# A change to a kernel

A Trainium2 kernel in raw Bass. Each change is traced through the code before it is run; then its result is given, and at the end why.

## The inputs

From the reference program:

~~~python
D_MODEL = 1024
BATCH = 1
SEQ = 1024
DEPTH = 1
DEC_BATCH = 8
DEC_SEQ = 4
PAST_LEN = 1024
PAGE_SIZE = 128
N_HEADS = 8
HEAD_DIM = 64
N_KV_HEADS = 2
GROUP = N_HEADS // N_KV_HEADS
NSA_WIDTH = N_HEADS * HEAD_DIM
KV_WIDTH = N_KV_HEADS * HEAD_DIM
CMP_LEN = 32
CMP_STRIDE = 16
CMP_HIDDEN = 128
SLC_BLK = 64
TOP_N = 16
WINDOW = 512
Q_BLOCK = 128
ROPE_THETA = 10000.0
ATTN_SCALE = HEAD_DIM ** -0.5
FORCE_BONUS = 1e4
NEG_INF = -1e30
GMLP_WIDTH = 512
GMLP_GROUPS = 8
GMLP_GROUP_DIM = GMLP_WIDTH // GMLP_GROUPS
GMLP_CHUNK = 128
N_MEM = 256
CROSS_HEADS = 4
CROSS_HEAD_DIM = D_MODEL // CROSS_HEADS
CROSS_SCALE = CROSS_HEAD_DIM ** -0.5
D_FF = -(-8 * D_MODEL // (3 * 256)) * 256
NORM_EPS = 1e-6
IN_SIZES = (NSA_WIDTH, KV_WIDTH, KV_WIDTH, KV_WIDTH, KV_WIDTH, KV_WIDTH, KV_WIDTH, N_HEADS * 3,
            GMLP_WIDTH, GMLP_WIDTH, D_MODEL, D_MODEL)
IN_WIDTH = sum(IN_SIZES)
IN_SPLITS = tuple(sum(IN_SIZES[:i + 1]) for i in range(len(IN_SIZES) - 1))
~~~

The reference program's inputs, by name, type and shape:

~~~text
x_prompt: float32 [1, 1024, 1024]
x_sample: float32 [8, 4, 1024]
mem_prompt: float32 [1, 256, 1024]
cache_cmp_k: float32 [1, 80, 128, 2, 64]
cache_cmp_v: float32 [1, 80, 128, 2, 64]
cache_slc_k: float32 [1, 80, 128, 2, 64]
cache_slc_v: float32 [1, 80, 128, 2, 64]
page_table: int32 [8, 8]
state_win_k: float32 [1, 8, 512, 2, 64]
state_win_v: float32 [1, 8, 512, 2, 64]
cache_mem_k: float32 [1, 8, 256, 4, 256]
cache_mem_v: float32 [1, 8, 256, 4, 256]
g_mix: float32 [1, 1024]
w_in: float32 [1, 1024, 4376]
cmp_pe: float32 [1, 2, 32, 64]
cmp_w1: float32 [1, 2, 32, 64, 128]
cmp_w2: float32 [1, 2, 128, 64]
gmlp_ln_g: float32 [1, 512]
gmlp_ln_b: float32 [1, 512]
gmlp_ws: float32 [1, 8, 128, 128]
gmlp_bs: float32 [1, 8, 128]
w_branch_a: float32 [1, 512, 1024]
w_branch_b: float32 [1, 512, 1024]
w_out: float32 [1, 1024, 1024]
g_cross: float32 [1, 1024]
g_mem: float32 [1, 1024]
w_cq: float32 [1, 1024, 1024]
w_ck: float32 [1, 1024, 1024]
w_cv: float32 [1, 1024, 1024]
w_co: float32 [1, 1024, 1024]
g_ffn: float32 [1, 1024]
w_gate: float32 [1, 1024, 2816]
w_up: float32 [1, 1024, 2816]
w_down: float32 [1, 2816, 1024]
g_final: float32 [1024]
~~~

## The kernel

This version passes the check below. Parts that the changes do not touch are left out, as marked.

~~~python
from contextlib import ExitStack
import numpy as np
import concourse.bass as bass
from concourse import mybir
# ... lines 5 to 10 stand in the diff
D = 1024
KD = D // P
NP = 1024
NB = 8
NS = 4
TS = NB * NS
T = NP + TS
NT = NP // P
CH = 3
C = T // CH
HD = 64
G = 4
CMP = 63
SRC = NB + 1
PAIRS = 512
PAGES = 8
N_POOL = 80
WIN = 512
NM = 256
FF = 2816
KF = FF // P
EPS = 1e-6
NEG = -1e30
# ... lines 34 to 87 left out
class Chain:
    def __init__(self, eng, sem):
        self.eng, self.sem, self.n = eng, sem, 0
    def __call__(self, ins):
        self.n += 1
        ins.then_inc(self.sem, 1)
        self.eng.wait_ge(self.sem, self.n)
class Stream:
    def __init__(self, sem, name, tiles, sets, loads=1):
        self.tiles, self.sets, self.loads = tiles, sets, loads
        self.w_in = [sem(f"{name}_w{s}") for s in range(2)]
        self.done = sem(f"{name}_done")
        self.freed = sem(f"{name}_freed")
    def load(self, sp, copies):
        with sp.Fori(0, self.tiles // 2) as it:
            for s in range(2):
                sp.wait_ge(self.done, 6 * it + 3 * s + 3)
                for dst, src in copies(2 * it + s, s):
                    sp.dma_start(dst, src).then_inc(self.w_in[s], 16)
    def multiply(self, pe, groups):
        pe.sem_inc(self.done, 6)
        with pe.Fori(0, self.tiles // 2) as it:
            for s in range(2):
                pe.wait_ge(self.w_in[s], 16 * self.loads * it + 16 * self.loads)
                for c in range(CH):
                    pe.wait_ge(self.freed, 6 * it + 3 * s + c + 1)
                    for out, terms in groups((3 * s + c) % self.sets, s, c):
                        for j, (lhsT, rhs) in enumerate(terms):
                            last = pe.matmul(out, lhsT, rhs, start=j == 0, stop=j == len(terms) - 1)
                    last.then_inc(self.done, 1)
    def take(self, eng, use):
        eng.sem_inc(self.freed, self.sets)
        with eng.Fori(0, self.tiles // 2) as it:
            for s in range(2):
# ... lines 122 to 127 stand in the diff
    with ExitStack() as top, nc.allow_non_contiguous_dma(reason="small tables"):
        taken = []
        def sem(name):
            taken.append(nc.alloc_semaphore(name))
            return taken[-1]
        def clear_semaphores():
            nc.clear_and_free_semaphores(taken)
            nc.all_engine_barrier()
            taken.clear()
        def sb(ctx, name, shape, dt=F32):
            return ctx.enter_context(nc.sbuf_tensor(name, shape, dt))
# ... lines 139 to 185 stand in the diff
        tp = banks(ctx, 4)
        const_in, ones_set = sem("const_in"), sem("ones_set")
        x_in = [sem(f"x_in{s}") for s in range(3)]
        turned = [sem(f"x_turned{h}") for h in range(2)]
        taken = [sem(f"x_taken{h}") for h in range(2)]
        with nc.Block() as block:
            @block.sync
            def _(sp):
                sp.dma_start(ident[:], i["c_ident"]).then_inc(const_in, 16)
                sp.dma_start(xin[0:TS, 2, :], i["x_sample"].rearrange("b s d -> (b s) d")).then_inc(x_in[2], 16)
                with sp.Fori(0, NT // 2) as it:
                    for s in range(2):
                        sp.wait_ge(turned[1], 2 * it + s + 1)
                        sp.dma_start(xin[:, s, :], i["x_prompt"][0, bass.ds((2 * it + s) * P, P), :]).then_inc(x_in[s], 16)
            @block.gpsimd
            def _(pool):
                pool.memset(ones[:], 1.0).then_inc(ones_set, 1)
            def turn(pe, h, s, rows, src):
                for k in range(4):
                    last = pe.transpose(tp[2 * h + s][:, k * P:k * P + rows], src[:, (4 * h + k) * P:(4 * h + k + 1) * P],
                                        ident[0:rows, 0:rows])
                last.then_inc(turned[h], 1)
            @block.tensor
            def _(pe):
                pe.wait_ge(const_in, 16 * 6)
                pe.sem_inc(turned[0], 2)
                pe.sem_inc(turned[1], 2)
# ... lines 213 to 219 left out
                for h in range(2):
                    pe.wait_ge(taken[h], NT + 1)
                    turn(pe, h, 0, TS, xin[0:TS, 2, :])
            def take(eng, h, copy):
                eng.sem_inc(taken[h], 2)
# ... lines 225 to 229 left out
                eng.wait_ge(turned[h], NT + 3)
# ... lines 231 to 233 left out
            def _(act):
                for n, name in enumerate(("g_mix", "g_cross", "g_mem", "g_ffn")):
                    act.dma_start(gains[:, n, :], i[name][0].rearrange("(k p) -> p k", p=P)).then_inc(const_in, 16)
                act.dma_start(gains[:, 4, :], i["g_final"].rearrange("(k p) -> p k", p=P)).then_inc(const_in, 16)
                take(act, 0, act.copy)
            @block.vector
            def _(dve):
                take(dve, 1, dve.tensor_copy)
def norm(nc, name, sem, sb, banks, src, dst, width, chunks, gains, g, ones):
    n = width // chunks
    with ExitStack() as ctx:
        sq = sb(ctx, f"{name}_sq", [P, 2, KD, n])
        part = sb(ctx, f"{name}_part", [P, chunks, n])
        std = sb(ctx, f"{name}_std", [P, chunks, n])
        ps = banks(ctx, chunks)
        squared, summed, spread, rooted, chain = (sem(f"{name}_{x}") for x in ("squared", "summed", "spread", "rooted", "chain"))
        with nc.Block() as block:
            @block.scalar
            def _(act):
                for c in range(chunks):
                    if c >= 2:
                        act.wait_ge(summed, c - 1)
                    act.square(sq[:, c % 2], src[:, 0:KD, c * n:(c + 1) * n]).then_inc(squared, 1)
                for c in range(chunks):
                    act.wait_ge(chain, c + 1)
                    act.sqrt(std[:, c], std[:, c]).then_inc(rooted, 1)
            @block.tensor
            def _(pe):
                for c in range(chunks):
                    pe.wait_ge(summed, c + 1)
                    pe.matmul(ps[c][:, 0:n], ones[:], part[:, c], start=True, stop=True).then_inc(spread, 1)
            @block.vector
            def _(dve):
                for c in range(chunks):
                    dve.wait_ge(squared, c + 1)
                    dve.tensor_reduce(part[:, c], sq[:, c % 2].rearrange("p k t -> p t k"), X, ALU.add).then_inc(summed, 1)
                ch = Chain(dve, chain)
                for c in range(chunks):
                    dve.wait_ge(spread, c + 1)
                    ch(dve.tensor_scalar(std[:, c], ps[c][:, 0:n], 1.0 / D, EPS, ALU.mult, ALU.add))
                for c in range(chunks):
                    dve.wait_ge(rooted, c + 1)
                    ch(dve.reciprocal(part[:, c], std[:, c]))
# ... lines 277 to 282 stand in the diff
        slots = sb(ctx, "in_w", [P, 4, KD, P])
        ps = banks(ctx, 6)
        parts = [(Stream(sem, "q", 4, 6, loads=2), qk, ACT.Copy, 0), (Stream(sem, "kv", 6, 6), qk[:, 4:10], ACT.Copy, 2),
                 (Stream(sem, "uv", 8, 6), uv, ACT.Gelu_apprx_tanh, 0)]
        def q_load(n, s):
            return [(slots[:, s, :, HD * h:HD * h + HD], w[:, :, bass.ds(n * HD + G * HD * h, HD)]) for h in range(2)]
        with nc.Block() as block:
            @block.sync
            def _(sp):
                parts[0][0].load(sp, q_load)
                parts[1][0].load(sp, lambda n, s: [(slots[:, 2 + s], w[:, :, bass.ds(4 * P + n * P, P)])])
                sp.wait_ge(parts[0][0].done, 6 + 3 * 4)
                parts[2][0].load(sp, lambda n, s: [(slots[:, s], w[:, :, bass.ds(U_COL + n * P, P)])])
            @block.tensor
            def _(pe):
                for n, (st, _, _, slot) in enumerate(parts):
                    if n:
                        before = parts[n - 1][0]
                        pe.wait_ge(before.freed, before.sets + 3 * before.tiles)
                    st.multiply(pe, lambda b, s, c: [(ps[b][:, 0:C], [(slots[:, slot + s, k, :], hT[:, k, cols(c)]) for k in range(KD)])])
            @block.scalar
            def _(act):
                for st, dst, func, _ in parts:
                    st.take(act, lambda n, b, c: act.activation(dst[:, bass.ds(n, 1), cols(c)].rearrange("p a t -> p (a t)"),
                                                                ps[b][:, 0:C], func))
ROPED = (0, 1, 2, 3, 4, 6, 8)
def rope(nc, i, sem, sb, banks, qk):
    with ExitStack() as ctx:
# ... lines 311 to 314 left out
        ps = banks(ctx, 2)
        table_in, rotated, done, sin_done = sem("table_in"), sem("rotated"), sem("roped"), sem("rope_sin")
        cos_done = sem("rope_cos")
        units = [(tile, c) for tile in ROPED for c in range(CH)]
        with nc.Block() as block:
            @block.sync
            def _(sp):
                for dst, name in ((cos, "c_cos"), (sin, "c_sin"), (rot, "c_rot")):
                    sp.dma_start(dst[:], i[name]).then_inc(table_in, 16)
            @block.tensor
            def _(pe):
                pe.wait_ge(table_in, 48)
                for u, (tile, c) in enumerate(units):
                    if u >= 2:
                        pe.wait_ge(sin_done, u - 1)
                    pe.matmul(ps[u % 2][:, 0:C], rot[:], qk[:, tile, cols(c)], start=True, stop=True).then_inc(rotated, 1)
            @block.gpsimd
            def _(pool):
                pool.wait_ge(table_in, 48)
                for u, (tile, c) in enumerate(units):
                    if u >= 2:
                        pool.wait_ge(done, u - 1)
                    pool.tensor_tensor(t[:, u % 2, 1], qk[:, tile, cols(c)], cos[:, cols(c)], ALU.mult).then_inc(cos_done, 1)
# ... lines 338 to 349 left out
def rows_and_gmlp(nc, i, o, sem, sb, banks, hT, qk, uv, vtok, gates, ident):
    with ExitStack() as ctx:
# ... lines 352 to 367 left out
        ps = banks(ctx, 8)
        loaded, lane0, lane_in, ws_turned, ws_kept = sem("gm_loaded"), sem("lane0"), sem("lane_in"), sem("ws_turned"), sem("ws_kept")
        a_full, b_full, v_full, s_full = (sem(f"rw_{x}_full") for x in "abvs")
        copied, v_kept, v_rooted, var_ready, chain, vn_ready, s_used = (
# ... lines 372 to 376 left out
        after = []
# ... lines 378 to 382 left out
        def at(t):
            return slice(t * P, t * P + rows(t))
        with nc.Block() as block:
# ... lines 386 to 403 left out
            def _(pool):
# ... lines 405 to 408 left out
                for t in range(NT + 1):
# ... lines 410 to 412 left out
                    for n, name in enumerate(("cmp_k", "cmp_v", "slc_k", "slc_v", "win_k", "win_v")):
                        if t < NT:
                            if n >= 4 and t < 4:
                                continue
                            dst = o[f"new_{name}_p"][0, 0].rearrange(flat)
                            r0 = t * P - (WIN if n >= 4 else 0)
                            dst = dst[r0:r0 + P]
                        elif n < 4:
                            dst = o[f"new_{name}_s"][0].rearrange("b s h d -> (b s) (h d)")
                        else:
                            dst = o[f"new_{name}_s"][0, :, WIN - NS:WIN].rearrange("b s h d -> b s (h d)")
# ... lines 424 to 487 left out
            def _(dve):
                ch = Chain(dve, chain)
# ... lines 490 to 543 left out
        ps = banks(ctx, 8)
        loaded, table_in, chain = sem("cmp_loaded"), sem("cmp_table"), sem("cmp_chain")
# ... lines 546 to 548 left out
        summed, bias_sum, bias_kept, gelu_done, out_done = (sem(f"cmp_{x}") for x in ("summed", "bsum", "bias", "gelu", "out"))
        rest_kept = sem("cmp_rest")
        halves = [(0, 5), (5, SRC)]
# ... lines 552 to 571 left out
            def _(sp):
                sp.dma_start(table[:], i["page_table"].rearrange("(o b) j -> o (b j)", o=1)).then_inc(table_in, 16)
                for k in range(2):
                    sp.dma_start(w1[:, k], i["cmp_w1"][0, k].rearrange("(j a) d f -> (a d) j f", a=2)).then_inc(loaded, 16)
                    sp.dma_start(pe_in[:, k], i["cmp_pe"][0, k].rearrange("(j a) d -> (a d) j", a=2)).then_inc(loaded, 16)
                sp.dma_start(w2[:], i["cmp_w2"][0].rearrange("k f d -> f k d")).then_inc(loaded, 16)
                gather(sp, 0)
            @block.gpsimd
            def _(pool):
                gather(pool, 1)
# ... lines 582 to 664 left out
            def _(act):
                keep(act, 0, act.copy)
            @block.vector
            def _(dve):
                keep(dve, 1, dve.tensor_copy)
                dve.wait_ge(out_done, 2)
                for n in range(3):
                    b0, b1 = 4 * n, min(4 * n + 4, SRC)
                    dve.tensor_copy(cv[:, b0:b1, :].rearrange("p b c -> p (b c)"), ps[n][0:CMP, 0:(b1 - b0) * P])
# ... lines 674 to 688 left out
        ps = banks(ctx, 4)
# ... lines 690 to 693 left out
        pv, chain, out_turned, out_kept = sem("at_pv"), sem("at_chain"), sem("at_out_turned"), sem("at_out_kept")
        units = [(t, None, None, "cmp") if n < 0 else (t, n // 4, n // 2 % 2, ("sel", "win")[n % 2])
                 for t in range(NT) for n in range(-1, 16)]
# ... lines 697 to 713 left out
            def _(sp):
                for dst, name in ((diag, "c_diag"), (far, "c_far"), (seen, "c_seen"), (hidden, "c_hidden")):
                    sp.dma_start(dst[:], i[name]).then_inc(loaded, 16)
# ... lines 717 to 877 left out
def attend_sample(nc, i, o, sem, sb, banks, qk, uv, gates, ck, cv, oT, ident):
# ... lines 879 to 881 left out
    with ExitStack() as ctx:
# ... lines 883 to 905 left out
        chain, ready, expd, cmp_p, probs_ready, summed, small_mm = (sem(f"sa_{x}") for x in ("chain", "ready", "exp", "cmp_p", "probs", "summed", "mm"))
        small_kept = sem("sa_small_kept")
        per = 12 + 1 + 4
        def gather(eng, q):
            eng.wait_ge(table_in, 16)
            for grp in range(2):
                for v, (pool, state) in enumerate((("cache_slc_k", "state_win_k"), ("cache_slc_v", "state_win_v"))):
                    pages = i[pool][0].rearrange("g p h d -> g p (h d)")
                    for bb in range(4):
# ... lines 915 to 923 left out
                        with eng.Fori(0, PAGES // 2) as j:
                            at = eng.value_load(table[0:1, bass.ds(2 * j + (b * PAGES + q), 1)], min_val=0, max_val=N_POOL - 1)
# ... lines 926 to 929 left out
        with nc.Block() as block:
            @block.sync
            def _(sp):
                sp.dma_start(table[:], i["page_table"].rearrange("(o b) j -> o (b j)", o=1)).then_inc(table_in, 16)
                for dst, name in ((same, "c_same"), (shared, "c_shared"), (new, "c_new"), (old, "c_old"), (row_of, "c_row_of"),
                                  (hg, "c_hg"), (block_no, "c_block")):
                    src = i[name].rearrange("p x j -> p (x j)") if name == "c_hg" else i[name]
# ... lines 937 to 941 left out
            def _(pool):
                pool.memset(q_rows[:], 0.0).then_inc(zeroed, 1)
                gather(pool, 1)
# ... lines 945 to 948 left out
            def _(pe):
# ... lines 950 to 954 left out
                def turn_keys(b):
                    grp, bb = b // 4, b % 4
                    load = 8 * grp + bb
# ... lines 958 to 985 left out
                for grp in range(2):
# ... lines 987 to 1010 left out
                    for b in range(b0, b0 + 4):
                        load = 8 * grp + 4 + b % 4
# ... lines 1013 to 1015 left out
                        terms = [(v[:, j], pT[:, j, r]) for j in range(12)]
# ... lines 1017 to 1021 left out
            def keep(eng, copy, which, grp, ns):
                for n in ns:
# ... lines 1024 to 1027 left out
                    src = tp[n % 2]
# ... lines 1029 to 1056 left out
            def _(dve):
                ch = Chain(dve, chain)
# ... lines 1059 to 1064 left out
                for grp in range(2):
# ... lines 1066 to 1097 left out
                    dve.tensor_scalar(probs[:, PW:PC], probs[:, PW:PC], one[:, 11:12], small[:, 1, 2:3], ALU.mult, ALU.mult).then_inc(probs_ready, 1)
# ... lines 1099 to 1104 left out
def merge(nc, i, sem, sb, banks, hT, oT, uv, qk):
# ... lines 1106 to 1108 left out
    with ExitStack() as ctx:
        slots = sb(ctx, "mg_w", [P, 2, 24, P])
        free = uv[:, 4:8, :].rearrange("p a t -> p (a t)")
        sg = free[:, 0:4 * C].rearrange("p (b m t) -> p b m t", b=2, m=2)
        prod = free[:, 4 * C:8 * C].rearrange("p (b m t) -> p b m t", b=2, m=2)
        ps = banks(ctx, 8)
        st = Stream(sem, "mg", 8, 2, loads=5)
        gated, chain = sem("mg_gated"), sem("mg_chain")
        with nc.Block() as block:
            @block.sync
            def _(sp):
                st.load(sp, lambda n, s: [
                    (slots[:, s, 0:8], w[:, :, bass.ds(GA_COL + n * P, P)]),
                    (slots[:, s, 8:16], w[:, :, bass.ds(GB_COL + n * P, P)]),
                    (slots[0:HD, s, 16:20], wa[0, :, :, bass.ds(n * P, P)]),
                    (slots[HD:P, s, 16:20], wa[1, :, :, bass.ds(n * P, P)]),
                    (slots[:, s, 20:24], wb[:, :, bass.ds(n * P, P)])])
            @block.tensor
            def _(pe):
                st.multiply(pe, lambda b, s, c: [
                    (ps[4 * b][:, 0:C], [(slots[:, s, k], hT[:, k, cols(c)]) for k in range(8)]),
                    (ps[4 * b + 1][:, 0:C], [(slots[:, s, 8 + k], hT[:, k, cols(c)]) for k in range(8)]),
                    (ps[4 * b + 2][:, 0:C], [(slots[:, s, 16 + k], oT[:, k, cols(c)]) for k in range(4)]),
                    (ps[4 * b + 3][:, 0:C], [(slots[:, s, 20 + k], uv[:, k, cols(c)]) for k in range(4)])])
            @block.scalar
            def _(act):
                with act.Fori(0, 4) as it:
                    for j in range(6):
                        act.wait_ge(st.done, 6 * it + j + 7)
                        act.wait_ge(chain, 18 * it + 3 * j + 3)
                        for m in range(2):
                            last = act.activation(sg[:, j % 2, m], ps[4 * (j % 2) + m][:, 0:C], ACT.Sigmoid)
                        last.then_inc(gated, 1)
            @block.vector
            def _(dve):
                dve.sem_inc(st.freed, 2)
                dve.sem_inc(chain, 6)
                with dve.Fori(0, 4) as it:
                    for j in range(6):
                        b = j % 2
                        dve.wait_ge(gated, 6 * it + j + 1)
                        dve.wait_ge(chain, 18 * it + 3 * j + 3)
                        dve.tensor_tensor(prod[:, b, 0], sg[:, b, 0], ps[4 * b + 2][:, 0:C], ALU.mult).then_inc(chain, 1)
                        dve.tensor_tensor(prod[:, b, 1], sg[:, b, 1], ps[4 * b + 3][:, 0:C], ALU.mult).then_inc(chain, 1)
                        dve.wait_ge(chain, 18 * it + 3 * j + 8)
# ... lines 1154 to 1225 stand in the diff
        hmT = sb(outer, "hmT", [P, KD, NM])
        with ExitStack() as ctx:
            rows = sb(ctx, "mem_rows", [P, 2, D])
            tp = banks(ctx, 4)
            mem_in, turned = sem("mem_in"), sem("mem_turned")
            with nc.Block() as block:
                @block.sync
                def _(sp):
                    sp.dma_start(rows[:], i["mem_prompt"][0].rearrange("(m p) c -> p m c", p=P)).then_inc(mem_in, 16)
                @block.tensor
                def _(pe):
                    pe.wait_ge(mem_in, 16)
                    for m in range(2):
                        for h in range(2):
                            for k in range(4):
                                last = pe.transpose(tp[2 * m + h][:, k * P:(k + 1) * P], rows[:, m, (4 * h + k) * P:(4 * h + k + 1) * P], ident[:])
                            last.then_inc(turned, 1)
                @block.vector
                def _(dve):
                    for m in range(2):
                        for h in range(2):
                            dve.wait_ge(turned, 2 * m + h + 1)
                            dve.tensor_copy(memT[:, 4 * h:4 * h + 4, m * P:(m + 1) * P], tp[2 * m + h][:].rearrange("p (k c) -> p k c", k=4))
        norm(nc, "mem", sem, sb, banks, memT, hmT, NM, 1, gains, g, ones)
        with ExitStack() as ctx:
            slots = sb(ctx, "mem_w", [P, 2, KD, 512])
            rows = memT[:].rearrange("p k m -> p (k m)").rearrange("p (m c) -> p m c", m=2)
            ps = banks(ctx, 4)
            w_in = [sem(f"mem_w{s}") for s in range(2)]
            done, kept, turned, row_kept, stored = (sem(f"mkv_{x}") for x in ("done", "kept", "turned", "rows", "stored"))
            with nc.Block() as block:
                @block.sync
                def _(sp):
                    for n in range(4):
                        if n >= 2:
                            sp.wait_ge(done, (4, 8)[n - 2])
                        w = i[("w_ck", "w_cv")[n // 2]][0].rearrange("(k p) n -> p k n", p=P)
                        sp.dma_start(slots[:, n % 2], w[:, :, (n % 2) * 512:(n % 2) * 512 + 512]).then_inc(w_in[n % 2], 16)
                    for n, (src, name) in enumerate(((rows, "new_mem_k_p"), (mv, "new_mem_v_p"))):
                        sp.wait_ge(row_kept, 4 * n + 4)
                        sp.dma_start(o[name][0, 0].rearrange("(m p) h d -> p m (h d)", p=P), src[:]).then_inc(stored, 16)
                    sp.wait_ge(stored, 32)
                @block.tensor
                def _(pe):
                    for n in range(8):
                        pe.wait_ge(w_in[n // 4], 16)
# ... lines 1272 to 1276 left out
                        last.then_inc(done, 1)
# ... lines 1278 to 1295 left out
                def _(act):
                    for n in range(8):
                        act.wait_ge(done, n + 1)
                        act.copy(mkT[:, n, :], ps[n % 2][:, 0:NM]).then_inc(kept, 1)
                @block.vector
                def _(dve):
                    for u in range(8):
                        dve.wait_ge(turned, u + 1)
                        if u < 4:
                            dst = rows[:, u // 2, 512 * (u % 2):512 * (u % 2) + 512]
                        else:
                            dst = mv[:, u % 2, 512 * (u // 2 - 2):512 * (u // 2 - 2) + 512]
                        dve.tensor_copy(dst, ps[2 + u % 2][:]).then_inc(row_kept, 1)
CSCALE = (D // 4) ** -0.5
def cross_prompt(nc, sem, sb, banks, uv, qk, mkT, mv, ident):
    with ExitStack() as ctx:
# ... lines 1312 to 1316 left out
        ps = banks(ctx, 6)
        q_in, score, peak, expd, normed, pt, pt_kept, pv, out_kept, chain = (
# ... lines 1319 to 1321 left out
            def _(pool):
                with pool.Fori(0, NT // 2) as it:
                    for s in range(2):
                        pool.wait_ge(score, 8 * it + 4 * s + 4)
                        pool.tensor_copy(qt[:, s], uv[:, :, bass.ds((2 * it + s) * P, P)]).then_inc(q_in, 1)
# ... lines 1327 to 1389 left out
def cross_sample(nc, i, sem, sb, banks, uv, qk, ident):
    with ExitStack() as ctx:
# ... lines 1392 to 1400 left out
        zeroed, q_ready, keys, score, peak, expd, normed, pt, pt_kept, pv, chain = (
# ... lines 1402 to 1404 left out
        loads = [(name, 4 * grp + b) for grp in range(2) for name in ("cache_mem_k", "cache_mem_v") for b in range(4)]
        with nc.Block() as block:
# ... lines 1407 to 1417 left out
            def _(pool):
                pool.memset(q_rows[:], 0.0).then_inc(zeroed, 1)
            @block.tensor
            def _(pe):
                pe.wait_ge(q_ready, KD)
                for grp in range(2):
# ... lines 1424 to 1446 left out
                    for bb in range(4):
# ... lines 1448 to 1450 left out
                        for k in range(KD):
                            r = 32 * bb + NS * (k // 2)
                            at = k * TS + NS * b
# ... lines 1454 to 1467 left out
            def _(act):
                for grp in keep(act, act.copy, 1):
                    act.wait_ge(peak, grp + 1)
                    act.activation(probs[:, grp], sc[grp][:, 0:NM], ACT.Exp, bias=one[:, grp, 0:1], scale=CSCALE,
                                   accum_out=one[:, grp, 1:2]).then_inc(expd, 1)
# ... lines 1473 to 1517 left out
            def _(act):
                keep(act, 0, act.copy)
            @block.vector
            def _(dve):
                keep(dve, 1, dve.tensor_copy)
# ... lines 1523 to 1552 left out
~~~

## The check

Each version is built for the chip and then run in the instruction-level simulator with its race detector on. The run must end, and the outputs must be finite and agree with the reference within bounds. A version can fail by a data race, a semaphore race, a deadlock, NaN or inf, wrong values, a read of memory that it has not written, or a refusal by the build. The simulator fills memory that was never written with NaN and refuses most reads of bytes that still belong to an earlier tile.

## Change 1, to the kernel above

~~~diff
--- before.py
+++ after.py
@@ -5,6 +5,7 @@
 ALU = mybir.AluOpType
 ACT = mybir.ActivationFunctionType
 F32 = mybir.dt.float32
+F32R = mybir.dt.float32r
 I32 = mybir.dt.int32
 X = mybir.AxisListType.X
 P = 128
@@ -122,6 +123,62 @@
                 for c in range(CH):
                     eng.wait_ge(self.done, 6 * it + 3 * s + c + 7)
                     use(2 * it + s, (3 * s + c) % self.sets, c).then_inc(self.freed, 1)
+class SplitStream:
+    def __init__(self, sb, sem, ctx, name, depth, sets):
+        self.sets = sets
+        self.raw = sb(ctx, f"{name}_raw", [P, 2, depth, P])
+        self.w_hi = sb(ctx, f"{name}_w_hi", [P, 2, depth, P], F32R)
+        self.w_lo = sb(ctx, f"{name}_w_lo", [P, 2, depth, P], F32R)
+        self.w_in = [sem(f"{name}_w{s}") for s in range(2)]
+        self.rounded, self.split, self.passed, self.done, self.freed = (
+            sem(f"{name}_{x}") for x in ("rounded", "split", "passed", "done", "freed"))
+    def load(self, sp, first, tiles, copies):
+        with sp.Fori(0, tiles // 2) as it:
+            for s in range(2):
+                sp.wait_ge(self.split, 2 * it + (first + s + 1))
+                for dst, src in copies(2 * it + s, self.raw[:, s]):
+                    sp.dma_start(dst, src).then_inc(self.w_in[s], 16)
+    def start_split(self, pool):
+        pool.sem_inc(self.split, 2)
+    def split_weights(self, pool, first, tiles, depth):
+        with pool.Fori(0, tiles // 2) as it:
+            for s in range(2):
+                raw, hi, lo = (x[:, s, 0:depth] for x in (self.raw, self.w_hi, self.w_lo))
+                pool.wait_ge(self.w_in[s], 32 * it + (16 * first + 32))
+                pool.wait_ge(self.done, 6 * it + (3 * first + 3 * s + 3))
+                pool.sem_inc(self.passed, 1)
+                pool.tensor_copy(hi, raw).then_inc(self.rounded, 1)
+                pool.wait_ge(self.rounded, 2 * it + (first + s + 1))
+                pool.sem_inc(self.passed, 1)
+                pool.tensor_tensor(lo, raw, hi.bitcast(F32), ALU.subtract).then_inc(self.split, 1)
+    def start_multiply(self, pe):
+        pe.sem_inc(self.done, 6)
+    def multiply(self, pe, first, tiles, groups, ready=None):
+        with pe.Fori(0, tiles // 2) as it:
+            for s in range(2):
+                pe.wait_ge(self.split, 2 * it + (first + s + 3))
+                for c in range(CH):
+                    if ready is not None:
+                        pe.wait_ge(ready, c + 1)
+                    pe.wait_ge(self.freed, 6 * it + (3 * first + 3 * s + c + 1))
+                    for out, k0, terms in groups((3 * s + c) % self.sets, c):
+                        for k, (x_hi, x_lo) in enumerate(terms):
+                            hi, lo = self.w_hi[:, s, k0 + k, :], self.w_lo[:, s, k0 + k, :]
+                            pe.matmul(out, hi, x_hi, start=k == 0, stop=False)
+                            pe.matmul(out, hi, x_lo, start=False, stop=False)
+                            last = pe.matmul(out, lo, x_hi, start=False, stop=k == len(terms) - 1)
+                    last.then_inc(self.done, 1)
+    def start_take(self, eng):
+        eng.sem_inc(self.freed, self.sets)
+    def take(self, eng, first, tiles, use):
+        with eng.Fori(0, tiles // 2) as it:
+            for s in range(2):
+                for c in range(CH):
+                    eng.wait_ge(self.done, 6 * it + (3 * first + 3 * s + c + 7))
+                    use(2 * it + s, (3 * s + c) % self.sets, c).then_inc(self.freed, 1)
+def halves(raw, src, depth):
+    h = depth // 2
+    return [(raw[:, 0:h], src[:, 0:h]), (raw[:, h:depth], src[:, h:depth])]
 def cols(c):
     return slice(c * C, c * C + C)
 def build(nc, i, o):
@@ -139,47 +196,55 @@
         def banks(ctx, n):
             return [ctx.enter_context(nc.psum_tensor(f"bank{k}_{nc.next_id()}", [P, 512], F32)) for k in range(n)]
         xT = sb(top, "xT", [P, KD, T])
-        hT = sb(top, "hT", [P, KD, T])
         ident = sb(top, "ident", [P, P])
         ones = sb(top, "ones", [P, P])
         gains = sb(top, "gains", [P, 5, KD])
         G_MIX, G_CROSS, G_MEM, G_FFN, G_FINAL = range(5)
+        def halved(ctx, name):
+            return sb(ctx, f"{name}_hi", [P, KD, T], F32R), sb(ctx, f"{name}_lo", [P, KD, T], F32R)
         load_x(nc, i, sem, sb, banks, xT, ident, ones, gains)
-        norm(nc, "mix", sem, sb, banks, xT, hT, T, CH, gains, G_MIX, ones)
         with ExitStack() as mid:
             qk = sb(mid, "qk", [P, 10, T])
-            uv = sb(mid, "uv", [P, 8, T])
-            with ExitStack() as att:
-                vtok = sb(att, "vtok", [P, NT, 2, P])
-                gates = sb(att, "gates", [P, NT + 1, 24])
+            with ExitStack() as mix:
+                hT = sb(mix, "hT", [P, KD, T])
+                norm(nc, "mix", sem, sb, banks, xT, hT, T, CH, gains, G_MIX, ones)
+                uv = sb(mix, "uv", [P, 8, T])
+                vtok = sb(mix, "vtok", [P, NT, 2, P])
+                gates = sb(mix, "gates", [P, NT + 1, 24])
                 project(nc, i, sem, sb, banks, hT, qk, uv)
                 rope(nc, i, sem, sb, banks, qk)
                 rows_and_gmlp(nc, i, o, sem, sb, banks, hT, qk, uv, vtok, gates, ident)
-                ck = sb(att, "ck", [P, SRC, CMP])
-                cv = sb(att, "cv", [CMP, SRC, P])
-                compress(nc, i, o, sem, sb, banks, uv, ck, cv, ident)
-                oT = sb(att, "oT", [P, G, T])
-                attend_prompt(nc, i, sem, sb, banks, qk, vtok, gates, ck, cv, oT, ident)
-                attend_sample(nc, i, o, sem, sb, banks, qk, uv, gates, ck, cv, oT, ident)
-                clear_semaphores()
-                merge(nc, i, sem, sb, banks, hT, oT, uv, qk)
-            add_product(nc, "out", sem, sb, banks, i["w_out"][0], qk, xT, KD)
-            norm(nc, "cross", sem, sb, banks, xT, hT, T, CH, gains, G_CROSS, ones)
-            plain_product(nc, "cq", sem, sb, banks, i["w_cq"][0], hT, uv)
+                with ExitStack() as att:
+                    ck = sb(att, "ck", [P, SRC, CMP])
+                    cv = sb(att, "cv", [CMP, SRC, P])
+                    compress(nc, i, o, sem, sb, banks, uv, ck, cv, ident)
+                    oT = sb(att, "oT", [P, G, T])
+                    attend_prompt(nc, i, sem, sb, banks, qk, vtok, gates, ck, cv, oT, ident)
+                    attend_sample(nc, i, o, sem, sb, banks, qk, uv, gates, ck, cv, oT, ident)
+                    clear_semaphores()
+                    merge(nc, i, sem, sb, banks, hT, oT, uv, qk)
+            cqT = sb(mid, "cqT", [P, KD, T])
+            with ExitStack() as parts:
+                hi, lo = halved(parts, "mix")
+                add_product(nc, "out", sem, sb, banks, i["w_out"][0], qk, hi, lo, xT)
+                norm_split(nc, "cross", sem, sb, banks, xT, hi, lo, gains, G_CROSS, ones)
+                plain_product(nc, "cq", sem, sb, banks, i["w_cq"][0], hi, lo, cqT)
             with ExitStack() as mem:
                 mkT = sb(mem, "mkT", [P, KD, NM])
                 mv = sb(mem, "mv", [P, 2, D])
                 memory(nc, i, o, sem, sb, banks, mkT, mv, ident, ones, gains, G_MEM)
-                cross_prompt(nc, sem, sb, banks, uv, qk, mkT, mv, ident)
-            cross_sample(nc, i, sem, sb, banks, uv, qk, ident)
-            add_product(nc, "co", sem, sb, banks, i["w_co"][0], qk, xT, KD)
-        norm(nc, "ffn", sem, sb, banks, xT, hT, T, CH, gains, G_FFN, ones)
+                cross_prompt(nc, sem, sb, banks, cqT, qk, mkT, mv, ident)
+            cross_sample(nc, i, sem, sb, banks, cqT, qk, ident)
+            with ExitStack() as parts:
+                hi, lo = halved(parts, "cross")
+                add_product(nc, "co", sem, sb, banks, i["w_co"][0], qk, hi, lo, xT)
         with ExitStack() as ffn:
-            aT = sb(ffn, "aT", [P, KF, T])
-            gate_up(nc, i, sem, sb, banks, hT, aT)
-            add_product(nc, "down", sem, sb, banks, i["w_down"][0], aT, xT, KF)
-        norm(nc, "final", sem, sb, banks, xT, hT, T, CH, gains, G_FINAL, ones)
-        store_y(nc, o, sem, sb, banks, hT, ident)
+            hi, lo = halved(ffn, "ffn")
+            norm_split(nc, "ffn", sem, sb, banks, xT, hi, lo, gains, G_FFN, ones)
+            feed_forward(nc, i, sem, sb, banks, hi, lo, xT)
+        yT = sb(top, "yT", [P, KD, T])
+        norm(nc, "final", sem, sb, banks, xT, yT, T, CH, gains, G_FINAL, ones)
+        store_y(nc, o, sem, sb, banks, yT, ident)
 def load_x(nc, i, sem, sb, banks, xT, ident, ones, gains):
     with ExitStack() as ctx:
         xin = sb(ctx, "xin", [P, 3, D])
@@ -277,6 +342,56 @@
                     for k in range(KD):
                         dve.scalar_tensor_tensor(dst[:, k, c * n:(c + 1) * n], src[:, k, c * n:(c + 1) * n], gains[:, g, k:k + 1],
                                                  part[:, c], ALU.mult, ALU.mult)
+def norm_split(nc, name, sem, sb, banks, src, hi, lo, gains, g, ones):
+    units = [(c, k) for c in range(CH) for k in range(KD)]
+    with ExitStack() as ctx:
+        sq = sb(ctx, f"{name}_sq", [P, 2, KD, C])
+        part = sb(ctx, f"{name}_part", [P, CH, C])
+        h = sb(ctx, f"{name}_h", [P, 4, C])
+        ps = banks(ctx, CH)
+        squared, summed, spread, rooted, chain, scaled, rounded, split = (
+            sem(f"{name}_{x}") for x in ("squared", "summed", "spread", "rooted", "chain", "scaled", "rounded", "split"))
+        with nc.Block() as block:
+            @block.scalar
+            def _(act):
+                for c in range(CH):
+                    if c >= 2:
+                        act.wait_ge(summed, c - 1)
+                    act.square(sq[:, c % 2], src[:, 0:KD, cols(c)]).then_inc(squared, 1)
+                for c in range(CH):
+                    act.wait_ge(chain, c + 1)
+                    act.sqrt(part[:, c], part[:, c]).then_inc(rooted, 1)
+                for u, (c, k) in enumerate(units):
+                    act.wait_ge(scaled, u + 1)
+                    act.copy(hi[:, k, cols(c)], h[:, u % 4]).then_inc(rounded, 1)
+            @block.tensor
+            def _(pe):
+                for c in range(CH):
+                    pe.wait_ge(summed, c + 1)
+                    pe.matmul(ps[c][:, 0:C], ones[:], part[:, c], start=True, stop=True).then_inc(spread, 1)
+            @block.gpsimd
+            def _(pool):
+                for u, (c, k) in enumerate(units):
+                    pool.wait_ge(rounded, u + 1)
+                    pool.tensor_tensor(lo[:, k, cols(c)], h[:, u % 4], hi[:, k, cols(c)].bitcast(F32), ALU.subtract).then_inc(split, 1)
+            @block.vector
+            def _(dve):
+                for c in range(CH):
+                    dve.wait_ge(squared, c + 1)
+                    dve.tensor_reduce(part[:, c], sq[:, c % 2].rearrange("p k t -> p t k"), X, ALU.add).then_inc(summed, 1)
+                ch = Chain(dve, chain)
+                for c in range(CH):
+                    dve.wait_ge(spread, c + 1)
+                    ch(dve.tensor_scalar(part[:, c], ps[c][:, 0:C], 1.0 / D, EPS, ALU.mult, ALU.add))
+                for c in range(CH):
+                    dve.wait_ge(rooted, c + 1)
+                    ch(dve.reciprocal(part[:, c], part[:, c]))
+                    for k in range(KD):
+                        u = KD * c + k
+                        if u >= 4:
+                            dve.wait_ge(split, u - 3)
+                        dve.scalar_tensor_tensor(h[:, u % 4], src[:, k, cols(c)], gains[:, g, k:k + 1],
+                                                 part[:, c], ALU.mult, ALU.mult).then_inc(scaled, 1)
 def project(nc, i, sem, sb, banks, hT, qk, uv):
     w = i["w_in"][0].rearrange("(k p) n -> p k n", p=P)
     with ExitStack() as ctx:
@@ -1154,72 +1269,127 @@
                         dve.sem_inc(st.freed, 1)
                         dve.tensor_tensor(qk[:, bass.ds(2 * it + j // 3, 1), cols(j % 3)].rearrange("p a t -> p (a t)"),
                                           prod[:, b, 0], prod[:, b, 1], ALU.add).then_inc(chain, 1)
-def add_product(nc, name, sem, sb, banks, w, src, xT, k_tiles):
+def add_product(nc, name, sem, sb, banks, w, src, hi, lo, xT):
     w = w.rearrange("(k p) n -> p k n", p=P)
     with ExitStack() as ctx:
-        slots = sb(ctx, f"{name}_w", [P, 2, k_tiles, P])
         ps = banks(ctx, 6)
-        st = Stream(sem, name, KD, 6)
+        st = SplitStream(sb, sem, ctx, name, KD, 6)
+        rounded, split = sem(f"{name}_x_rounded"), sem(f"{name}_x_split")
         with nc.Block() as block:
             @block.sync
             def _(sp):
-                st.load(sp, lambda n, s: [(slots[:, s], w[:, :, bass.ds(n * P, P)])])
+                st.load(sp, 0, KD, lambda n, raw: halves(raw, w[:, :, bass.ds(n * P, P)], KD))
+            @block.gpsimd
+            def _(pool):
+                st.start_split(pool)
+                st.split_weights(pool, 0, KD, KD)
             @block.tensor
             def _(pe):
-                st.multiply(pe, lambda b, s, c: [(ps[b][:, 0:C], [(slots[:, s, k, :], src[:, k, cols(c)]) for k in range(k_tiles)])])
+                st.start_multiply(pe)
+                st.multiply(pe, 0, KD, lambda b, c: [(ps[b][:, 0:C], 0, [(hi[:, k, cols(c)], lo[:, k, cols(c)]) for k in range(KD)])],
+                            ready=split)
+            @block.scalar
+            def _(act):
+                for c in range(CH):
+                    act.copy(hi[:, :, cols(c)], src[:, 0:KD, cols(c)]).then_inc(rounded, 1)
             @block.vector
             def _(dve):
+                for c in range(CH):
+                    dve.wait_ge(rounded, c + 1)
+                    dve.tensor_tensor(lo[:, :, cols(c)], src[:, 0:KD, cols(c)], hi[:, :, cols(c)].bitcast(F32), ALU.subtract).then_inc(split, 1)
                 def use(n, b, c):
                     x = xT[:, bass.ds(n, 1), cols(c)].rearrange("p a t -> p (a t)")
                     return dve.tensor_tensor(x, x, ps[b][:, 0:C], ALU.add)
-                st.take(dve, use)
-def plain_product(nc, name, sem, sb, banks, w, src, dst):
+                st.start_take(dve)
+                st.take(dve, 0, KD, use)
+def plain_product(nc, name, sem, sb, banks, w, hi, lo, dst):
     w = w.rearrange("(k p) n -> p k n", p=P)
     with ExitStack() as ctx:
-        slots = sb(ctx, f"{name}_w", [P, 2, KD, P])
         ps = banks(ctx, 6)
-        st = Stream(sem, name, KD, 6)
+        st = SplitStream(sb, sem, ctx, name, KD, 6)
         with nc.Block() as block:
             @block.sync
             def _(sp):
-                st.load(sp, lambda n, s: [(slots[:, s], w[:, :, bass.ds(n * P, P)])])
+                st.load(sp, 0, KD, lambda n, raw: halves(raw, w[:, :, bass.ds(n * P, P)], KD))
+            @block.gpsimd
+            def _(pool):
+                st.start_split(pool)
+                st.split_weights(pool, 0, KD, KD)
             @block.tensor
             def _(pe):
-                st.multiply(pe, lambda b, s, c: [(ps[b][:, 0:C], [(slots[:, s, k, :], src[:, k, cols(c)]) for k in range(KD)])])
+                st.start_multiply(pe)
+                st.multiply(pe, 0, KD, lambda b, c: [(ps[b][:, 0:C], 0, [(hi[:, k, cols(c)], lo[:, k, cols(c)]) for k in range(KD)])])
             @block.scalar
             def _(act):
-                st.take(act, lambda n, b, c: act.copy(dst[:, bass.ds(n, 1), cols(c)].rearrange("p a t -> p (a t)"), ps[b][:, 0:C]))
-def gate_up(nc, i, sem, sb, banks, hT, aT):
-    wg, wu = (i[n][0].rearrange("(k p) n -> p k n", p=P) for n in ("w_gate", "w_up"))
+                st.start_take(act)
+                st.take(act, 0, KD, lambda n, b, c: act.copy(dst[:, bass.ds(n, 1), cols(c)].rearrange("p a t -> p (a t)"), ps[b][:, 0:C]))
+def feed_forward(nc, i, sem, sb, banks, hi, lo, xT):
+    DEPTH = 6
+    GROUPS = [(f, min(DEPTH, KF - f)) for f in range(0, KF, DEPTH)]
+    wg, wu, wd = (i[n][0].rearrange("(k p) n -> p k n", p=P) for n in ("w_gate", "w_up", "w_down"))
     with ExitStack() as ctx:
-        slots = sb(ctx, "gu_w", [P, 2, 2, KD, P])
-        sg = sb(ctx, "silu", [P, 3, C])
+        a_hi = sb(ctx, "a_hi", [P, DEPTH, T], F32R)
+        a_lo = sb(ctx, "a_lo", [P, DEPTH, T], F32R)
+        sg = sb(ctx, "silu", [P, 2, C])
+        act_t = sb(ctx, "ff_act", [P, 2, C])
         ps = banks(ctx, 6)
-        st = Stream(sem, "gu", KF, 3, loads=2)
-        silu = sem("silu_done")
+        st = SplitStream(sb, sem, ctx, "ff", 2 * KD, 3)
+        silu, chain = sem("ff_silu"), sem("ff_chain")
+        plan, at = [], 0
+        for f, size in GROUPS:
+            plan.append((at, at + size, f, size))
+            at += size + KD
         with nc.Block() as block:
             @block.sync
             def _(sp):
-                st.load(sp, lambda n, s: [(slots[:, s, 0], wg[:, :, bass.ds(n * P, P)]), (slots[:, s, 1], wu[:, :, bass.ds(n * P, P)])])
+                for up_at, down_at, f, size in plan:
+                    st.load(sp, up_at, size, lambda n, raw: [(raw[:, 0:KD], wg[:, :, bass.ds(n * P + f * P, P)]),
+                                                            (raw[:, KD:2 * KD], wu[:, :, bass.ds(n * P + f * P, P)])])
+                    st.load(sp, down_at, KD, lambda n, raw: halves(raw, wd[:, f:f + size, bass.ds(n * P, P)], size))
+            @block.gpsimd
+            def _(pool):
+                st.start_split(pool)
+                for up_at, down_at, f, size in plan:
+                    st.split_weights(pool, up_at, size, 2 * KD)
+                    st.split_weights(pool, down_at, KD, size)
             @block.tensor
             def _(pe):
-                st.multiply(pe, lambda b, s, c: [(ps[2 * b + m][:, 0:C], [(slots[:, s, m, k, :], hT[:, k, cols(c)]) for k in range(KD)])
-                                                 for m in range(2)])
+                st.start_multiply(pe)
+                for up_at, down_at, f, size in plan:
+                    st.multiply(pe, up_at, size, lambda b, c: [
+                        (ps[2 * b + m][:, 0:C], m * KD, [(hi[:, k, cols(c)], lo[:, k, cols(c)]) for k in range(KD)]) for m in range(2)])
+                    pe.wait_ge(chain, 3 * CH * (f + size))
+                    st.multiply(pe, down_at, KD, lambda b, c: [
+                        (ps[2 * b][:, 0:C], 0, [(a_hi[:, k, cols(c)], a_lo[:, k, cols(c)]) for k in range(size)])])
             @block.scalar
             def _(act):
-                with act.Fori(0, KF // 2) as it:
-                    for j in range(6):
-                        act.wait_ge(st.done, 6 * it + j + 7)
-                        act.wait_ge(st.freed, 6 * it + j + 1)
-                        act.activation(sg[:, j % 3], ps[2 * (j % 3)][:, 0:C], ACT.Silu).then_inc(silu, 1)
+                for up_at, _, f, size in plan:
+                    with act.Fori(0, size // 2) as it:
+                        for j in range(6):
+                            act.wait_ge(st.done, 6 * it + (CH * up_at + j + 7))
+                            if j >= 2 or f > 0:
+                                act.wait_ge(chain, 18 * it + (3 * (CH * f + j) - 3))
+                            act.activation(sg[:, j % 2], ps[2 * (j % 3)][:, 0:C], ACT.Silu).then_inc(silu, 1)
             @block.vector
             def _(dve):
-                dve.sem_inc(st.freed, 3)
-                with dve.Fori(0, KF // 2) as it:
-                    for j in range(6):
-                        dve.wait_ge(silu, 6 * it + j + 1)
-                        dve.tensor_tensor(aT[:, bass.ds(2 * it + j // 3, 1), cols(j % 3)].rearrange("p a t -> p (a t)"),
-                                          sg[:, j % 3], ps[2 * (j % 3) + 1][:, 0:C], ALU.mult).then_inc(st.freed, 1)
+                st.start_take(dve)
+                for up_at, down_at, f, size in plan:
+                    with dve.Fori(0, size // 2) as it:
+                        for j in range(6):
+                            u = CH * f + j
+                            a = act_t[:, j % 2]
+                            to_hi, to_lo = (x[:, bass.ds(2 * it + j // 3, 1), cols(j % 3)].rearrange("p a t -> p (a t)") for x in (a_hi, a_lo))
+                            dve.wait_ge(silu, 6 * it + (u + 1))
+                            dve.tensor_tensor(a, sg[:, j % 2], ps[2 * (j % 3) + 1][:, 0:C], ALU.mult).then_inc(chain, 1)
+                            dve.wait_ge(chain, 18 * it + (3 * u + 1))
+                            dve.sem_inc(st.freed, 1)
+                            dve.tensor_copy(to_hi, a).then_inc(chain, 1)
+                            dve.wait_ge(chain, 18 * it + (3 * u + 2))
+                            dve.tensor_tensor(to_lo, a, to_hi.bitcast(F32), ALU.subtract).then_inc(chain, 1)
+                    def use(n, b, c):
+                        x = xT[:, bass.ds(n, 1), cols(c)].rearrange("p a t -> p (a t)")
+                        return dve.tensor_tensor(x, x, ps[2 * b][:, 0:C], ALU.add)
+                    st.take(dve, down_at, KD, use)
 def memory(nc, i, o, sem, sb, banks, mkT, mv, ident, ones, gains, g):
     with ExitStack() as outer:
         memT = sb(outer, "memT", [P, KD, NM])
~~~

### Trace

1. The diff, hunk by hunk.
 - `F32R` is added.
 - `SplitStream` and `halves` are added: buffers `raw`, `w_hi`, `w_lo`; semaphores `w_in`, `rounded`, `split`, `passed`, `done`, `freed`.
 - `build`: `hT` moves into `mix`; `cqT`, the `halved` pairs and `yT` are new; `cqT` replaces `uv` in the cross calls.
 - `norm_split` is added: `sq`, `part`, a four-slot `h`, CH banks, eight semaphores.
 - `add_product` and `plain_product` move to `SplitStream` with six banks.
 - `gate_up` and the down product become `feed_forward`: `a_hi`, `a_lo`, two-slot `sg`, two-slot `act_t`, six banks, `silu`, `chain`.

2. Space, per partition. T = 1056, C = 352; one [P, 8, T] tensor is 33792 B.
 - In `parts`: `xT`, `cqT`, `hi`, `lo` make 135168, `qk` 42240, `ident`, `ones`, `gains` 1184, giving 178592. `norm_split` adds 22528 + 4224 + 5632 = 32384, total 210976. The Trainium skill gives about 208 KiB usable, so about 1,900 B remain.
 - In `feed_forward`: 33792 + 1184 + 67584 = 102560; `a_hi` and `a_lo` 50688; `sg` and `act_t` 5632; three weight buffers of 2·16·128·4 = 16384 make 49152. Total 208032, so about 4,800 B remain.
 Both fit.

3. `SplitStream.load` and `split_weights`. Can a DMA overwrite `raw` too early? `split` starts at 2. Tile n waits `split` ≥ n+1, so n−1 tiles are split, the last being n−2, the earlier owner of the slot. Tile 0 waits 1, tile 2 waits 3, tile 7 waits 8. The two copies per tile add 32, and `32 * it + (16 * first + 32)` is the full count for that slot because every `first` is even (0, 6, 14, 20, 28, 34, 42, 46). Closed.

4. Are `w_hi` and `w_lo` overwritten under a matmul? `done` starts at 6; tile n waits 3n+3, which means n−1 tiles multiplied. `rounded` ≥ n+1 stands between writing `hi` and reading it back, which the Pool cores need. PE waits `split` ≥ n+3, so tile n's `lo`, and `hi` before it, are written. Closed by `pool.wait_ge(self.done, 6 * it + (3 * first + 3 * s + 3))` and `pe.wait_ge(self.split, 2 * it + (first + s + 3))`.

5. Bank reuse. Unit u waits `freed` ≥ u+1 with `sets` given at the start, so unit u−sets has been freed. With 6 sets, unit 6 needs unit 0; with 3 sets, unit 6 needs unit 3. `take` waits `done` ≥ u+7. Consistent.

6. `add_product` operands. ScalarE writes `hi[:, :, cols(c)]` and raises `rounded`; VectorE waits, writes `lo`, and raises the local `split`; PE waits `ready` ≥ c+1. Writes precede reads under those names. No GpSimd instruction touches PSUM. `plain_product` reads `hi` and `lo` from `norm_split`, a finished block.

7. `norm_split`. Slot `h[:, u % 4]`: unit 4 waits `split` ≥ 1, unit 23 waits 20, so unit u−4's subtract is complete, and that subtract followed `rounded`. `part` in place: `tensor_scalar` follows `spread`, the square root follows `chain` ≥ c+1, the reciprocal follows `rooted`. `sq` for c = 2 waits `summed` ≥ 1. Nothing open.

8. `build` moves. `cqT` is written by `plain_product` before both cross calls; `hT` lives through `merge`; `yT` is written by `norm` before `store_y`. After `clear_semaphores` the new names add roughly nine per product, far from 256, the count on the core, of which some are reserved.

9. `feed_forward` plan. GROUPS are (0,6), (6,6), (12,6), (18,4); up_at = 0, 14, 28, 42; down_at = 6, 20, 34, 48. `chain` gains 3 per up unit, so before group f it stands at 9f, and `3 * CH * (f + size)` is the full count before the down product: 54 for the first. `a_hi` is rewritten only after VectorE's `take` has waited for every down unit. Does `dve.sem_inc(st.freed, 1)` fire too soon? It follows `chain` ≥ 3U+1, the completion of the multiply, which itself followed `silu`. Closed.

10. `act_t[:, j % 2]`. Unit U writes a slot read last by unit U−2's subtract, count 3(U−1). VectorE waited for 3(U−1)+2 during unit U−1, so the slot is free.

11. `sg[:, j % 2]`. ScalarE writes it; VectorE's multiply reads it. The guard is `if j >= 2 or f > 0: act.wait_ge(chain, 18 * it + (3 * (CH * f + j) - 3))`.
 - f = 0, it = 0: units 0 and 1 need no wait; unit 2 waits 3, so unit 0 is complete; unit 5 waits 12, units 0 to 3.
 - f = 6, it = 0, j = 0: U = 18, waits 51, units 0 to 16. Good.
 - f = 0, it = 1, j = 0: U = 6. The test is a Python one on `j` and `f` only, so no `chain` wait is emitted, on this trip or the third. Slot 0 was last used by unit 4.
 Does another wait order unit 4's multiply before ScalarE's write?

12. Following U = 6. ScalarE's wait is `st.done` ≥ 6 + 0 + 7 = 13, PE's completion of unit 6. PE waited `freed` ≥ 7 for it: 3 at the start plus four increments, units 0 to 3. Unit 3's increment is issued before unit 4's multiply. The weights of tile 2 need only `done` of tile 0. ScalarE's own preceding unit 5 waited `chain` ≥ 12, again units 0 to 3. So nothing orders VectorE's read of `sg[:, 0]` for unit 4 before ScalarE's write for unit 6. U = 7 likewise lacks unit 5, and U = 12 and 13 repeat it on the third trip. The removed code had three slots and `act.wait_ge(st.freed, 6 * it + j + 1)`, which matched three sets; two slots with three sets do not inherit that order.

13. Weighing. The streams, norms, space and names agree. The missing order on `sg` is structural: two accesses on different engines with no chain of waits, present in every run whatever the timing. The wait graph has no cycle in the counts worked. The `float32r` operands and `bitcast` views remain a smaller build uncertainty, on which the Trainium skill does not say enough. The forecast is a race on `silu` between the ScalarE activation and the VectorE multiply in the second trip of the first group.

Verdict before the run: it fails with a data race (chance of passing: 10 in 100).

### Result

The version failed with a data race.

~~~text
RaceCondition: Single-core race (core 0)
WRITE(silu) without proper synchronization with prior op READ(silu) which is DVE instruction #1572, but this WRITE is only synchronized with DVE instructions through #1571.
Prior Instruction I-16191 : DVE TensorTensor wait:S[ff_silu]>=R[DVE_tmp_16188] out=[dt.float32@ff_act_set:[[704, 128], [1, 352]]] in=[dt.float32@silu_set:[[704, 128], [1, 352]], dt.float32@bank3_13454_set:[[512, 128], [1, 352]]] op=AluOpType.mult  update:S[ff_chain]++1
Current Instruction I-15892 : ACT Activation wait:S[ff_done]>=R[Activation_tmp_15889] out=[dt.float32@silu_set:[[704, 128], [1, 352]]] in=[dt.float32@bank0_13451_set:[[512, 128], [1, 352]], 0, 1, 0] func=ActivationFunctionType.Silu  update:S[ff_silu]++1
~~~

## Trying a fix

Steps 11 and 12 found this. READ(silu), DVE #1572 on `bank3`, is unit 4's multiply; WRITE(silu), on `bank0` behind `ff_done`, is unit 6's activation, ordered only through #1571. The conditional `chain` wait is the line at fault; `freed` starts at 3 and can cover every trip.

~~~diff
--- before.py
+++ after.py
@@ -1368,6 +1368,5 @@
                         for j in range(6):
                             act.wait_ge(st.done, 6 * it + (CH * up_at + j + 7))
-                            if j >= 2 or f > 0:
-                                act.wait_ge(chain, 18 * it + (3 * (CH * f + j) - 3))
+                            act.wait_ge(st.freed, 6 * it + (CH * up_at + j + 2))
                             act.activation(sg[:, j % 2], ps[2 * (j % 3)][:, 0:C], ACT.Silu).then_inc(silu, 1)
             @block.vector
~~~

Unit V now waits `freed` ≥ V+2; with 3 given at the start, units through V−2 have freed, and each up unit frees only after its multiply completes. Unit 6 waits 8, which includes unit 4; units 0 and 1 wait 2 and 3. Down units count too, through `up_at`. No cycle arises, since unit V−2 never needs V, and space is unchanged. The main risk is a later fault or wrong values that the race hid. Chance of passing: 86 in 100.

The patched version passed the check.

The run confirms that `freed` orders both slots of `sg` on every trip; the patched version was not run on a chip. It cures the fault and keeps two slots. It asks for a little more order than `sg` needs: in each later group the first two up units now wait for a down unit's addition, V−2, which never touches `sg`. No other printed place shows the same slip.

## Why change 1 failed

The rule is that a write must be ordered after an earlier read of the same bytes; the simulator's race detector applies it, and the Trainium skill's architecture page calls unsynchronized access a real hazard. Before the change, three slots matched three sets, so one `freed` wait protected both. The same waits would stand on a chip, so none of them orders unit 6's write after unit 4's read there either; the version was not run on one.

The trace in hindsight. Steps 11 and 12 decided it; their counts (3, 12, 51, 13, 7, and the missing units 4 and 5) recount correctly.

Step 9 is false in "down_at = 6, 20, 34, 48": the last group starts at 42 with `size` 4, so its `down_at` is 46, as step 3 had it. Nothing followed from it. Step 4's "which the Pool cores need" is not shown: every operand there starts at partition 0 and covers 128 partitions, so each Pool core reads back only the partitions it wrote. The wait is in the code all the same, and nothing followed from the reason given.

Step 8's "far from 256" is a guess, since many semaphores stand in left-out lines. The doubt in step 13 over `float32r` and `bitcast` is settled for the build and the simulator: the patched version keeps both and passed. It also keeps the allocations summed in step 2.

To carry over. When a wait inside a hardware loop is emitted under a Python condition on the body index, work out the second trip: a wait left out for the sake of the first units is left out on every trip. When a buffer's slot count falls below the stream's set count, recount whether the stream's own waits still cover the slot's last reader.
